# A change to a kernel

A Trainium2 kernel in Tile. Each change is traced through the code before it is run; then its result is given, and at the end why.

## The inputs

From the reference program:

~~~python
D_MODEL = 1024
BATCH = 1
SEQ = 256
DEPTH = 2
MLSTM_HEADS = 4
MLSTM_HEAD_DIM = D_MODEL // MLSTM_HEADS
MLSTM_WIDTH = MLSTM_HEADS * MLSTM_HEAD_DIM
MLSTM_CHUNK = 64
QK_CONV_WIDTH = 4
CONV_WIDTH = D_MODEL
SHORT_CONV_K = 3
D_FF = 3584
N_EXPERTS = 8
TOP_K = 2
N_DENSE = (DEPTH + 1) // 2
N_MOE = DEPTH // 2
ALPHA = (2 * DEPTH) ** 0.25
BETA = (8 * DEPTH) ** -0.25
LN_EPS = 1e-5
SPLIT_SIZES = (2 * MLSTM_WIDTH, MLSTM_WIDTH, MLSTM_WIDTH, MLSTM_HEADS, MLSTM_HEADS,
               CONV_WIDTH, CONV_WIDTH, CONV_WIDTH, D_MODEL, D_MODEL)
PROJ_WIDTH = sum(SPLIT_SIZES)
kernel_name = 'hybrid_mlstm_shortconv_moe_deepnorm'
_drawn_inputs = setup_inputs
def setup_inputs(seed: int = 0) -> dict:
    key = jax.random.key(seed)
    ks = jax.random.split(key, 20)
    f32 = jnp.float32
    nrm = lambda k, shape, scale: jax.random.normal(k, shape, f32) * scale
    D, H, W, Wc = D_MODEL, MLSTM_HEADS, MLSTM_WIDTH, CONV_WIDTH
    b_gates = jnp.concatenate(
        [nrm(ks[5], (DEPTH, H), 0.1),
         jnp.linspace(3.0, 6.0, H, dtype=f32)[None, :] + nrm(ks[6], (DEPTH, H), 0.1)], axis=-1)
    return {
        'x': nrm(ks[0], (BATCH, SEQ, D), 1.0),
        'c': nrm(ks[1], (BATCH, D), 1.0),
        'w_ada': nrm(ks[2], (DEPTH, D, 6 * D), 0.5 * D ** -0.5),
        'b_ada': nrm(ks[3], (DEPTH, 6 * D), 0.02),
        'w_in': nrm(ks[4], (DEPTH, D, PROJ_WIDTH), D ** -0.5),
        'b_gates': b_gates,
        'conv_qk': nrm(ks[7], (DEPTH, QK_CONV_WIDTH, 2 * W), QK_CONV_WIDTH ** -0.5),
        'hn_gain': 1.0 + nrm(ks[8], (DEPTH, W), 0.05),
        'conv_short': nrm(ks[9], (DEPTH, SHORT_CONV_K, Wc), SHORT_CONV_K ** -0.5),
        'w_out': nrm(ks[10], (DEPTH, D, D), BETA * D ** -0.5),
        'ln_g': 1.0 + nrm(ks[11], (DEPTH, 2, D), 0.05),
        'ln_b': nrm(ks[12], (DEPTH, 2, D), 0.02),
        'dense_w13': nrm(ks[13], (N_DENSE, D, 2 * D_FF), D ** -0.5),
        'dense_w2': nrm(ks[14], (N_DENSE, D_FF, D), BETA * D_FF ** -0.5),
        'w_router': nrm(ks[15], (N_MOE, D, N_EXPERTS), D ** -0.5),
        'moe_w13': nrm(ks[16], (N_MOE, N_EXPERTS, D, 2 * D_FF), D ** -0.5),
        'moe_w2': nrm(ks[17], (N_MOE, N_EXPERTS, D_FF, D), BETA * D_FF ** -0.5),
    }
def setup_inputs(seed=0):
    import zlib
    import numpy as np
    out = dict(_drawn_inputs(seed))
    spreads = {}
    factors = {'hn_gain': 3.098}
    for name, (base, spread) in spreads.items():
        noise = np.random.default_rng([zlib.crc32(name.encode()), seed]).standard_normal(out[name].shape)
        drawn = base * np.exp(spread * noise) if base else spread * noise
        out[name] = __import__('jax').numpy.asarray(drawn.astype(out[name].dtype))
    for name, factor in factors.items():
        out[name] = (out[name] * factor).astype(out[name].dtype)
    return out
~~~

## The kernel

This version passes the check below. Parts that the changes do not touch are left out, as marked.

~~~python
from collections import deque
from contextlib import ExitStack
import concourse.bass as bass
import concourse.tile as tile
from concourse import mybir
from concourse._compat import with_exitstack
from concourse.masks import make_identity
F32 = mybir.dt.float32
F32R = mybir.dt.float32r
BF = mybir.dt.bfloat16
I32 = mybir.dt.int32
AF = mybir.ActivationFunctionType
OP = mybir.AluOpType
AX = mybir.AxisListType
IN_ORDER = {mybir.EngineType.DVE, mybir.EngineType.Activation}
D = 1024
S = 256
H = 4
DH = 256
FF = 3584
NE = 8
KC = D // 128
STEPS = FF // 512
ALPHA = 4.0 ** 0.25
EPS = 1e-5
OFF = 1000.0
# ... lines 27 to 31 left out
LAST_STEPS = 2
NR = NE - 1
C_QK, C_V, C_O, C_IG, C_FG = 0, 2048, 3072, 4096, 4100
C_CB, C_CC, C_CX, C_GA, C_GB = 4104, 5128, 6152, 7176, 8200
SH_A, SC_A, G_A, SH_F, SC_F, G_F = range(6)
# ... lines 37 to 39 left out
def trunk(ctx: ExitStack, tc: tile.TileContext, x, c, w_ada, b_ada, w_in, w_gates, b_gates, conv_qk,
# ... lines 41 to 43 left out
    V, A, T, G = nc.vector, nc.scalar, nc.tensor, nc.gpsimd
    const = ctx.enter_context(tc.tile_pool(name="const", bufs=1))
    wts = ctx.enter_context(tc.tile_pool(name="wts", bufs=1))
    big = ctx.enter_context(tc.tile_pool(name="big", bufs=6))
    half = ctx.enter_context(tc.tile_pool(name="half", bufs=5))
    rows = ctx.enter_context(tc.tile_pool(name="rows", bufs=1))
    small = ctx.enter_context(tc.tile_pool(name="small", bufs=2))
    before_moe = ctx.enter_context(ExitStack())
    dense = before_moe.enter_context(tc.tile_pool(name="dense", bufs=1))
    psum = ctx.enter_context(tc.tile_pool(name="psum", bufs=8, space=bass.MemoryType.PSUM))
    def bank(shape=(128, 512), name="bank"):
        return psum.tile(list(shape), F32, tag="bank", name=name)
    def t8(name, dt=F32):
        return big.tile([128, KC, S], dt, tag="t8", name=name)
    def tok8(name, dt=F32):
        return big.tile([128, 2, D], dt, tag="t8", name=name)
    def h4(name, dt=F32, shape=(128, 4, S)):
        return half.tile(list(shape), dt, tag="h4", name=name)
    def bcast(src, n):
        return bass.AP(tensor=src.tensor, offset=src.offset, ap=[[0, 128], [1, n]])
    def split(hi, lo, src):
        A.copy(hi, src)
        V.tensor_tensor(lo, src, hi.bitcast(F32), op=OP.subtract)
# ... lines 67 to 73 left out
    ring("raw", [wts.tile([128, 2048], F32, name=f"raw{i}") for i in range(NRAW)])
# ... lines 75 to 83 left out
    def load(unit_):
        src, a = unit_[0:2]
        raw = turn("raw")
# ... lines 87 to 89 left out
    def convert(raw, later=False):
        a = raw.shape[1]
        hi = turn("hi").rearrange("p (a b) -> p a b", a=a)
        lo = turn("lo").rearrange("p (a b) -> p a b", a=a)
# ... lines 94 to 101 left out
    using = []
    def fits():
        live = [x[2] for x in loaded] + [x[3] for x in made if x[3]] + using
# ... lines 105 to 107 left out
        loaded.extend((h, unit_[2], loads[0]) for h in halves(load(unit_)))
# ... lines 109 to 115 left out
        V.tensor_tensor(lo, raw, hi.bitcast(F32), op=OP.subtract)
        return hi, lo, None, None
    def convert_ahead(n, least=0):
        while sum(x[0] is not None for x in made) < n or len(made) < least:
            load_ahead(1)
            if not loaded:
                break
            raw, kind, i = loaded.popleft()
            hl = (None, None) if kind == "plain" else convert(raw)
            made.append((*hl, None, None) if kind == "split" else (*hl, raw, i))
    def state():
        return [list(q) for q in (plan, loaded, made)], {k: t[0] for k, t in turns.items()}, loads[0]
    def restore(st):
        for q, old in zip((plan, loaded, made), st[0]):
            q.clear()
            q.extend(old)
        for k, n in st[1].items():
# ... lines 133 to 146 stand in the diff
        return [hl for _ in range(2) for hl in unit()]
    def cols(w, group, kind="split"):
        return [(w[:, group * 2 + kh, :], 4, kind) for kh in range(2)]
    def rows_of(w, u0, n=2, kind="split"):
        return [(w[:, u0 + u, :], 2, kind) for u in range(n)]
    def units_of(w):
        return w.rearrange("u p n -> p u n")
    def kview(w):
        return w.rearrange("(c p) n -> p c n", p=128)
    ident = const.tile([128, 128], F32, name="ident")
    make_identity(nc, ident)
    both = const.tile([128, 64], F32, name="both")
    V.tensor_tensor(both, ident[:, 0:64], ident[:, 64:128], op=OP.add)
    ones = const.tile([128, 128], F32, name="ones")
# ... lines 161 to 171 left out
        for d, src in srcs:
            nc.scalar.dma_start(r[d], src)
        pt = bank()
# ... lines 175 to 201 left out
    def ada_acc(l, s, hf, accs=None):
        c0 = s * D + hf * 512
        acc = accs or [dense.tile([128, 512], F32, tag=f"acc{i}", bufs=2 - i, name=f"acc{i}") for i in range(2)]
        for jh in range(2):
            raw = load((wada[l][:, (s * 2 + hf) * 2 + jh, :], 4))
# ... lines 207 to 216 left out
    def ada_col(l, s, dst, plus, hf, accs=None):
        acc = ada_acc(l, s, hf, accs)
# ... lines 219 to 227 left out
    def ada_row(l, s, dst, hf):
# ... lines 229 to 231 left out
        acc, = ada_acc(l, s, hf)
# ... lines 233 to 247 left out
        dst = small.tile([128, 8], F32, tag="adac", bufs=4, name="adac")
        tasks.extend([lambda hf=hf: ada_col(l, s, dst, plus, hf) for hf in range(2)])
        return dst
    def row_tasks(l, s):
        dst = (rows if s == G_F else dense).tile([128, D], F32, tag="g1", name="g1")
        tasks.extend([lambda hf=hf: ada_row(l, s, dst, hf) for hf in range(2)])
# ... lines 254 to 256 left out
        V.tensor_scalar(t, var, EPS, None, op0=OP.add)
        G.tensor_tensor(dst, t, neghalf, op=OP.pow)
# ... lines 259 to 267 left out
        def __init__(self, tb, y, xA, g1):
            self.tb, self.y, self.xA, self.g1 = tb, y, xA, g1
            self.r = h4("r", F32, (128, 2, 512))
            self.st = small.tile([128, 2, 6], F32, tag="st", name="st")
# ... lines 272 to 293 left out
        for tb in range(2):
# ... lines 295 to 301 left out
        V.tensor_tensor(Gc, g, sc1, op=OP.mult)
        V.tensor_tensor(Bc, b, sc1, op=OP.mult)
        V.tensor_tensor(Bc, Bc, sh, op=OP.add)
        return Gc, Bc
    def affine_tile(n, m):
        return small.tile([128, 512], F32, tag="hf", bufs=2, name="hf").rearrange("p (a b) -> p a b", a=n)[:, :, 0:m]
# ... lines 308 to 313 left out
        pt = bank((128, 4, 128))
        for cc in range(4):
# ... lines 316 to 320 left out
        for cc in range(4):
            ch = q * 4 + cc
            affine(t[:, cc], pt[:, cc], Gc[:, ch:ch + 1], Bc[:, ch:ch + 1], on_act)
        cs, s = slice(q * 4, q * 4 + 4), slice(tb * 128, tb * 128 + 128)
# ... lines 325 to 330 left out
        parts = list(unit())
# ... lines 332 to 358 left out
        for k2, (whi, wlo) in enumerate(unit()):
# ... lines 360 to 369 left out
        out_ = group_banks()
# ... lines 371 to 373 left out
    def passes(o, ahi, alo, whi, wlo, start, stop):
        T.matmul(o, ahi, whi, start=start, stop=False)
        T.matmul(o, alo, whi, start=False, stop=False)
        T.matmul(o, ahi, wlo, start=False, stop=stop)
    def proj_units(y, parts, k0, ahi, alo, start, stop):
        for tb in range(2):
# ... lines 380 to 395 left out
        for src, dst in ((slice(4, 8), slice(0, 4)), (slice(0, 4), slice(32, 36))):
# ... lines 397 to 409 left out
        A.activation(e, e, AF.Ln, bias=1.0)
        V.scalar_tensor_tensor(f, f, 0.0, e, op0=OP.min, op1=OP.subtract)
        V.tensor_tensor_scan(bb, ones[0:4, 0:1].to_broadcast([4, S]), f, 0.0, op0=OP.mult, op1=OP.add)
        V.tensor_tensor(r, r, bb, op=OP.subtract)
        V.tensor_tensor_scan(M, r, r, 0.0, op0=OP.max, op1=OP.max)
        V.tensor_tensor(e, bb, M, op=OP.add)
# ... lines 416 to 442 left out
        A.activation(W, W, AF.Exp, scale=-1.0)
        for d0 in (0, 256):
            G.affine_select(W[:, d0:d0 + 128], W[:, d0:d0 + 128], pattern=[[1, 128]], compare_op=OP.is_ge,
                            fill=0.0, base=0, channel_multiplier=-1)
        ps = bank()
# ... lines 448 to 456 left out
        for tb in range(2):
# ... lines 458 to 481 left out
        pt = bank((128, 2, S))
        for tb in range(2):
# ... lines 484 to 497 left out
        hi, lo = t8("h_hi", F32R), t8("h_lo", F32R)
# ... lines 499 to 541 left out
        lead[0] = AHEAD
# ... lines 543 to 615 left out
        lead[0] = 0
# ... lines 617 to 620 left out
        parts = two_units()
# ... lines 622 to 628 left out
    def ffn(norms, gb, Gc, Bc, l, g1):
        z = tok8("z")
        hi, lo = t8("h_hi", F32R), t8("h_lo", F32R)
        y = []
        def down(j, ghi, glo):
            if j == 0:
                y.extend([bank() for _ in range(2)] for _ in range(2))
            if j < STEPS - 1:
                for u in range(2):
                    for i, hl in enumerate(unit()):
                        proj_units(y, [hl], 2 * u + i, ghi, glo, j == 0 and u == 0 and i == 0, False)
            else:
                parts = two_units()
                convert_ahead(2)
                proj_units(y, parts, 0, ghi, glo, False, True)
        def up_tokens():
            s = h4("s", F32, (128, 2, 512))
            pas = {}
            def s_half(c0, tb, kh, parts):
# ... lines 648 to 650 left out
                for k in range(kh * 4, kh * 4 + 4):
                    whi, wlo = parts[k // 2]
# ... lines 653 to 661 left out
            ghi, glo = h4("g_hi", F32R), h4("g_lo", F32R)
# ... lines 663 to 673 left out
        for j in range(1, STEPS):
# ... lines 675 to 682 left out
            ghi, glo = h4("g_hi", F32R), h4("g_lo", F32R)
# ... lines 684 to 695 left out
    def moe(ctx, norms, gb, Gc, Bc, l, g1):
# ... lines 697 to 699 left out
        def h_out(tb, q, pt, on_act):
            for cc in range(4):
                ch = q * 4 + cc
# ... lines 703 to 712 left out
        for q in range(2):
            h_out(0, q, pts[q], True)
        ws = [next_half() for _ in range(2)]
        n1.out(z)
        before_moe.close()
        const = ctx.enter_context(tc.tile_pool(name="mconst", bufs=1))
        small = ctx.enter_context(tc.tile_pool(name="msmall", bufs=2))
        xgs = ctx.enter_context(tc.tile_pool(name="xgs", bufs=1))
        reorder("raw", [xgs.tile([128, 2048], F32, name=f"raw_moe{i}") for i in range(NRAW_MOE - NRAW - 1)]
# ... lines 722 to 734 stand in the diff
                        channel_multiplier=-1)
        ones_b = const.tile([128, 128], BF, name="ones_b")
        V.memset(ones_b, 1.0)
        lgT = small.tile([128, S], F32, tag="ss", bufs=4, name="lgT")[0:NE]
        def logits(tb):
            pl, ts = bank(), slice(tb * 128, tb * 128 + 128)
            for k in range(KC):
                T.matmul(pl[0:NE, 0:128], wr[:, k], hf[:, k, ts], start=k == 0, stop=k == KC - 1)
            return pl
        pls = [logits(0)]
        pts = [z_turned(1, z, q) for q in range(2)]
        made.append(low(*ws[0]))
        for q in range(2):
            h_out(1, q, pts[q], q == 0)
        A.copy(lgT[:, 0:128], pls[0][0:NE, 0:128])
# ... lines 750 to 752 left out
        pt = bank((128, 2, NE))
        for tb in range(2):
            T.transpose(pt[:, tb], lgT[:, tb * 128:tb * 128 + 128], ident[0:NE, 0:NE])
        def r8(name, n=NE, dt=F32):
            return const.tile([128, 2, n], dt, name=name)
# ... lines 758 to 769 left out
        V.tensor_tensor(mask, oh[0], oh[1], op=OP.add)
        pp = bank((128, 3, NE))
        for o, parts in ((2, ((ones_b, 0), (ones_b, 1))), (0, ((before, 0),)), (1, ((ones_b, 0), (before, 1)))):
            for i, (w, tb) in enumerate(parts):
                T.matmul(pp[:, o], w, mask[:, tb], start=i == 0, stop=i == len(parts) - 1)
        pos = r8("pos")
        V.scalar_tensor_tensor(pos, mask, -OFF, pp[:, 0:2], op0=OP.mult, op1=OP.add)
        gate = r8("gate")
        pos_r, gate_r = r8("pos_r", NR), r8("gate_r", NR)
        pos_x, gate_x = r8("pos_x", 1), r8("gate_x", 1)
        def col(t, e):
            return t[:, :, e:e + 1]
# ... lines 782 to 784 left out
        def order():
            key = const.tile([128, NR], F32, name="key")
            V.scalar_tensor_tensor(key, cnt[:, 0:NR], float(NE), iota8[:, 0, 0:NR], op0=OP.mult, op1=OP.subtract)
            above = const.tile([128, NR, NR], F32, name="above")
# ... lines 789 to 795 left out
            def ranked(src, dst):
                t = small.tile([128, NR, NR], F32, tag="rk", bufs=1, name="rk")
                V.tensor_tensor(t, sel_r, src[:, None, 0:NR].to_broadcast([128, NR, NR]), op=OP.mult)
                V.tensor_reduce(dst, t, axis=AX.X, op=OP.add)
# ... lines 800 to 802 left out
            cs = const.tile([128, NR], F32, name="cs")
# ... lines 804 to 815 left out
            for i, n in enumerate((5, 3)):
                V.tensor_scalar(few[:, i:i + 1], cs[:, NR - n:NR - n + 1], 64.0, None, op0=OP.is_gt)
            V.scalar_tensor_tensor(few[:, 0:1], few[:, 0:1], heavy, few[:, 1:2], op0=OP.mult, op1=OP.add)
            V.scalar_tensor_tensor(few[:, 0:1], light, 3.0, few[:, 0:1], op0=OP.mult, op1=OP.add)
            least = const.tile([128, 2], F32, name="least")
            V.tensor_scalar(least[:, 0:1], cs[:, 0:1], 160.0, None, op0=OP.is_le)
            V.tensor_scalar(least[:, 1:2], few[:, 0:1], 0.0, None, op0=OP.is_equal)
            V.tensor_tensor(least[:, 0:1], least[:, 0:1], least[:, 1:2], op=OP.mult)
            V.scalar_tensor_tensor(few[:, 0:1], few[:, 0:1], 1.0, least[:, 0:1], op0=OP.add, op1=OP.subtract)
            V.scalar_tensor_tensor(most, most, 6.0, few[:, 0:1], op0=OP.mult, op1=OP.add)
            V.tensor_copy(ints[:, NR:NE], most)
            for tb in range(2):
                ranked(pos[:, tb], pos_r[:, tb])
                ranked(gate[:, tb], gate_r[:, tb])
            for dst, src, o0, o6 in ((pos_x, pos_r, -128.0, -64.0), (gate_x, gate_r, 0.0, 0.0)):
                V.tensor_scalar(dst, col(src, 0), o0, heavy, op0=OP.add, op1=OP.mult)
# ... lines 832 to 851 stand in the diff
            Dm = small.tile([128, 2, len(blocks), 128], dt, tag="Dm", bufs=1, name="Dm")
            for tb in range(2):
                for i, pieces in enumerate(blocks):
                    w = 64 if narrow(pieces) else 128
# ... lines 856 to 863 stand in the diff
                for i2 in range(2):
                    ch = 2 * c2 + i2
                    pt = bank((128, 128))
                    for tb in range(2):
                        T.matmul(pt, z[:, tb, ch * 128:ch * 128 + 128], Dm[tb], start=tb == 0, stop=tb == 1)
                    affine(t[:, i2], pt, Gc[:, ch:ch + 1], Bc[:, ch:ch + 1], i2 == 0)
# ... lines 870 to 878 stand in the diff
                pt = bank((128, 2, n, 128))
                copy = A.copy if ch % 2 == 0 else V.tensor_copy
                for r in runs:
                    together = pair[r.start]
                    for o, h in enumerate((hhi, hlo)):
                        dst = pt[:, 0 if together else o, r].rearrange("p n s -> p (n s)")
                        for tb in range(2):
# ... lines 886 to 891 stand in the diff
                    for o in range(2):
                        copy(d[o][:, ch], pt[:, o, i])
# ... lines 894 to 901 stand in the diff
                    out_.append(Block(*d, pieces[0], left))
            return out_
        def back(block):
            pc, gc, slot = block
            pt = bank()
            for tb in range(2):
                t = small.tile([128, 128], F32, tag="Gt", bufs=1, name="Gt")
                V.tensor_scalar(t, slot, pc[:, tb], gc[:, tb], op0=OP.is_equal, op1=OP.mult)
                T.transpose(pt[:, tb * 128:tb * 128 + 128], t, ident)
            gs = small.tile([128, 1], F32, tag="gs", bufs=4, name="gs")
            V.tensor_reduce(gs, pt[:, 0:S], axis=AX.X, op=OP.add)
# ... lines 913 to 957 stand in the diff
                    V.tensor_tensor(dst, src, dst, op=OP.mult)
            return s
        def turned(xs, s):
            out_ = []
            for b, s_ in zip(xs, s):
                n = s_.shape[1] // 128
                pt = bank((128, n, 128))
                for cc in range(n):
                    T.transpose(pt[:, cc], s_[:, cc * 128:cc * 128 + 128], ident)
                if b.lo is None:
                    ghi, glo = small.tile([128, 2, 128], F32, tag="mg", bufs=3, name="mg")[:, 0:n], None
                    A.copy(ghi, pt)
                else:
                    ghi, glo = (small.tile([128, n, 128], F32R, tag=f"mg{p}", bufs=2, name=f"mg_{p}")
                                for p in ("hi", "lo"))
                    split(ghi, glo, pt)
# ... lines 974 to 1027 stand in the diff
        def last_norm():
            raw = turn("raw")
            g, b = raw[:, 0:D], raw[:, D:2 * D]
            nc.sync.dma_start(g, bcast(ln_g[l, 1], D))
            nc.sync.dma_start(b, bcast(ln_b[l, 1], D))
            for tb in range(2):
                st = small.tile([128, 2, 6], F32, tag="fst", name="fst")
                r = acc[:, tb].rearrange("p (a b) -> p a b", a=2)
                for hf_ in range(2):
                    stats(st, r, hf_)
                mv, rstd = mean_rstd(st)
                for hf_ in range(2):
                    hs = slice(hf_ * 512, hf_ * 512 + 512)
                    o = acc[:, tb, hs]
                    V.scalar_tensor_tensor(o, o, mv[:, 0:1], g[:, hs], op0=OP.subtract, op1=OP.mult)
                    V.scalar_tensor_tensor(o, o, rstd, b[:, hs], op0=OP.mult, op1=OP.add)
                    nc.sync.dma_start(out[0].rearrange("(t p) d -> p t d", p=128)[:, tb, hs], o)
        def dyn(w, e):
            return w[bass.ds(e, 1)].rearrange("o u p n -> p (o u) n")
        last = NE - 1
        class Expert:
            def __init__(self, w, xs, kind="split"):
                self.w, self.xs, self.kind = w, xs, kind
                self.ys, self.bk, self.s, self.g = [], [], None, None
        def part(ex, j, what):
# ... lines 1053 to 1076 stand in the diff
            for i, (ex, j) in enumerate(steps):
                ups = ["up"] if ex.kind == "plain" else ["up a", "up b"]
                out_.append((ex, j, ups[0]))
                if i:
                    out_.append((*steps[i - 1], "down"))
                out_ += [(ex, j, p) for p in ups[1:]]
            return out_ + [(*steps[-1], "down")]
        def run(parts, at):
            behind_ = []
# ... lines 1086 to 1092 stand in the diff
                part(ex, j, what)
                background()
                turn_all()
# ... lines 1096 to 1107 stand in the diff
        V.tensor_tensor(e2, m[1], m[0], op=OP.subtract)
        A.activation(e2, e2, AF.Exp)
        V.tensor_scalar(p[1], e2, 1.0, None, op0=OP.add)
        V.reciprocal(p[0], p[1])
        V.tensor_tensor(p[1], e2, p[0], op=OP.mult)
        for i in range(2):
            V.tensor_tensor(oh[i], oh[i], p[i].to_broadcast([128, 2, NE]), op=OP.mult)
        V.tensor_tensor(gate, oh[0], oh[1], op=OP.add)
        gate0 = r8("gate0")
        V.tensor_copy(gate0, gate)
        order()
        hhi, hlo = tok8("h_hi", F32R), tok8("h_lo", F32R)
        for tb in range(2):
            for q in range(2):
                pt = bank((128, 4, 128))
                for cc in range(4):
                    T.transpose(pt[:, cc], hf[:, q * 4 + cc, tb * 128:tb * 128 + 128], ident)
                ds = slice(q * 512, q * 512 + 512)
                split(hhi[:, tb, ds], hlo[:, tb, ds], pt.rearrange("p a b -> p (a b)"))
        acc = residual(z, *gb)
        regs = [nc.values_load(ints[0:1, r:r + 1], engines=[mybir.EngineType.SP], min_val=0, max_val=last)
                for r in range(NR)]
        w_r = [(dyn(moe_w13, r), dyn(moe_w2, r)) for r in regs]
        def ranked_block(r):
# ... lines 1132 to 1153 stand in the diff
        load_ahead(2 * NRAW_MOE)
        early = state()
        def rest_of_last():
            restore(early)
            e = Expert(e_last.w, e_last.xs)
            e.ys = list(e_last.ys)
            return e, LAST_STEPS, STEPS
        def ranked(x_0, x_6, narrow):
# ... lines 1162 to 1171 stand in the diff
                order__.append(p)
                while (p[2] == "down" or not n) and i < len(heavy_) and done * (len(light_) - 4) <= end * n:
                    order__.append(heavy_[i])
                    done, i = done + cost[i], i + 1
            order__ += heavy_[i:]
            assert [p[1:] for p in order__[0:2]] == [p[1:] for p in first] and order__[0][0] is ex[-1]
            def fetch(blocks, rs, dsts):
                got = gather([[(*ranked_block(r)[0:2], slots[2 if r >= NR - narrow else 0]) for r in b]
# ... lines 1180 to 1186 stand in the diff
                                              [x_pairs[:, i] for i in range(len(rs) // 2)])
            lead[0] = NHI_MOE
            plan.extend(u for p in order__[len(first):] for u in part_units(*p))
            run(order__, at)
            assert not plan and not made and not loaded
            last_norm()
        def general():
            e7 = rest_of_last()
            for q in (plan, loaded, made):
                q.clear()
            parts = parts_of(e7)
            plan.extend(u for p in parts for u in part_units(*p))
            run(parts, {})
            lead[0] = 0
            ctr = const.tile([128, 1], F32, name="ctr")
            V.memset(ctr, 0.0)
            V.memset(gate0[:, :, last:NE], 0.0)
            with tc.For_i(0, NE, 1) as e:
                one = small.tile([128, 2, NE], F32, tag="one", name="one")
                V.tensor_scalar(one, iota8, ctr, None, op0=OP.is_equal)
                pg = small.tile([128, 3, 2, 1], F32, tag="pg", name="pg")
                for i, src in enumerate((pos, gate0, gate)):
                    t = small.tile([128, 2, NE], F32, tag="one2", name="one2")
                    V.tensor_tensor(t, one, src, op=OP.mult)
# ... lines 1211 to 1234 stand in the diff
            else:
                with tc.If(choice < n + 1) as cond_:
                    ways[n]()
                with cond_.Else():
                    choose(n + 1)
        choose(0)
    def layer_units(w13, w2, parts=0):
        w13, w2 = units_of(w13), units_of(w2)
        out_, n = [], parts or STEPS
        for j in range(n + 1):
            a, b = (cols(w13, j), cols(w13, STEPS + j)) if j < n else ([], [])
            d = rows_of(w2, j * 2 - 2) if j else []
            out_ += a + d + b if parts else a + b + d
        return out_
# ... lines 1249 to 1261 left out
        parts = []
        for s, dst, plus in ((SH_A, sh0, 0.0), (SC_A, sc0, 1.0)):
# ... lines 1264 to 1269 left out
        V.tensor_scalar(xA, z, ALPHA, None, op0=OP.mult)
        return xA
    norms = None
    for l in range(2):
# ... lines 1274 to 1279 left out
        g1 = row_tasks(l, G_A)
# ... lines 1281 to 1293 left out
def _laid_out(inputs):
# ... lines 1295 to 1302 left out
    def up(w):
        n = w.shape[0]
        return w.reshape(n, 2, 4, 128, 2 * STEPS, 512).transpose(0, 4, 1, 3, 2, 5).reshape(n, 4 * STEPS, 128, 2048)
    def down(w):
        n = w.shape[0]
        return w.reshape(n, 2 * STEPS, 2, 128, D).transpose(0, 1, 3, 2, 4).reshape(n, 2 * STEPS, 128, 2048)
# ... lines 1309 to 1312 left out
def kernel(**inputs):
# ... lines 1314 to 1321 left out
    for name in _INS:
        a = _np.ascontiguousarray(inputs[name])
        arrays[f"in_{name}_dram"] = a
        args.append(nc.dram_tensor(f"in_{name}_dram", a.shape, _mybir.dt.from_np(a.dtype), kind="ExternalInput").ap())
    for i, (shape, dtype) in enumerate(_OUTS):
        dt = _mybir.dt.from_np(_np.dtype(dtype))
        args.append(nc.dram_tensor(f"out_{i}_dram", shape, dt, kind="ExternalOutput").ap())
# ... lines 1329 to 1333 left out
~~~

## The check

Each version is built for the chip and then run in the instruction-level simulator with its race detector on. The run must end, and the outputs must be finite and agree with the reference within bounds. A version can fail by a data race, a semaphore race, a deadlock, NaN or inf, wrong values, a read of memory that it has not written, or a refusal by the build. The simulator fills memory that was never written with NaN and refuses most reads of bytes that still belong to an earlier tile. Tile gives a tile its slot at its first write; tiles of one tag take their slots in the order in which the code first writes them, while other ready work may be reordered; a deadlock over slots is found when the kernel is built. The race detector takes semaphore waits and drains, with what follows from them, as order. Queue order serves between TensorE's matmuls and transposes, except in the row-tile case below; on another engine it does not order a compute instruction's write after an earlier compute instruction's read, whatever the distance. It also counts as data races, when nothing orders them, two engines on one PSUM bank and 32-partition quadrant, reads included; two matmuls from different row tiles of one tiling mode into one bank and quadrant; and two Pool instructions in which different Q7 cores both read or both write the same 16 partitions, the cores being counted from each operand's start partition. A wait on an engine's compute instruction covers its earlier compute instructions. Most reads of SBUF or PSUM bytes last written under another tensor's name are refused, padding included.

## Change 1, to the kernel above

~~~diff
--- before.py
+++ after.py
@@ -133,14 +133,14 @@
             turns[k][0] = n
         loads[0] = st[2]
     lead = [0]
-    def unit(parts=2, hold=False):
+    def unit(parts=2):
         for _ in range(2):
             convert_ahead(0, 1)
             w = made.popleft()
             if w[3]:
                 using.append(w[3])
             yield w[0:parts]
-            if w[3] and not hold:
+            if w[3]:
                 using.remove(w[3])
             convert_ahead(lead[0])
     def two_units():
@@ -722,13 +722,12 @@
                 + [big.tile([128, 2048], F32, tag="t8", name="raw_big")] + turns["raw"][1])
         iota8 = const.tile([128, 2, NE], F32, name="iota8")
         G.iota(iota8, pattern=[[0, 2], [1, NE]], base=0, channel_multiplier=0, allow_small_or_imprecise_dtypes=True)
-        slots = [const.tile([128, 128], F32, name=f"slots{i}") for i in range(4)]
+        slots = [const.tile([128, 128], F32, name=f"slots{i}") for i in range(3)]
         for i in range(2):
             G.iota(slots[i], pattern=[[1, 128]], base=128 * i - int(OFF), channel_multiplier=0,
                    allow_small_or_imprecise_dtypes=True)
-        for i, n in ((2, 64), (3, 32)):
-            G.iota(slots[i].rearrange("p (a b) -> p a b", b=n), pattern=[[0, 128 // n], [1, n]], base=-int(OFF),
-                   channel_multiplier=0, allow_small_or_imprecise_dtypes=True)
+        G.iota(slots[2].rearrange("p (a b) -> p a b", b=64), pattern=[[0, 2], [1, 64]], base=-int(OFF),
+               channel_multiplier=0, allow_small_or_imprecise_dtypes=True)
         before = const.tile([128, 128], BF, name="before")
         V.memset(before, 1.0)
         G.affine_select(before, before, pattern=[[1, 128]], compare_op=OP.is_gt, fill=0.0, base=0,
@@ -832,20 +831,17 @@
                 t = small.tile([128, 2, 1], F32, tag="px", name="px")
                 V.tensor_scalar(t, col(src, NR - 1), o6, light, op0=OP.add, op1=OP.mult)
                 V.tensor_tensor(dst, dst, t, op=OP.add)
-        bits, sets = deque(), {}
-        def xset(odd):
-            odd %= 2
-            if odd not in sets:
-                t = (big.tile([128, 2, KC, 128], F32R, tag="t8", name="x_parts1") if odd else
-                     xgs.tile([128, 2, KC, 128], F32R, name="x_parts0"))
-                sets[odd] = t[:, 0], t[:, 1]
-            return sets[odd]
+        bits = deque()
+        x_parts = xgs.tile([128, 2, KC, 128], F32R, name="x_parts")
         class Block:
             def __init__(self, hi, lo, place, ready=None):
-                self.hi, self.lo, self.place, self.ready = hi, lo, place, ready
-                self.tiles, self.side = 128 // hi.shape[-1], lo is None
-            def fewer(self, n, slot):
-                return Block(self.hi[:, :, 0:n], None, (*self.place[0:2], slot), self.ready)
+                self.hi, self.lo, self.places, self.ready = hi, lo, [place], ready
+                self.side = lo is None
+        class Tall:
+            side = False
+            def __init__(self, x, places, ready):
+                self.x, self.places, self.ready, self.n = x, places, ready, x.shape[-1]
+                self.in_bank = 512 // self.n
         def narrow(pieces):
             return pieces[0][2] is slots[2]
         def places(blocks, dt):
@@ -856,8 +852,8 @@
                     for c, (pc, gc, slot) in enumerate(pieces):
                         V.tensor_scalar(Dm[:, tb, i, c * w:c * w + w], slot[:, 0:w], pc[:, tb], None, op0=OP.is_equal)
             return [Dm[:, tb].rearrange("p n s -> p (n s)") for tb in range(2)]
-        def gather_z(block, odd):
-            Dm, (hi, lo) = places([[block]], F32), xset(odd)
+        def gather_z(block):
+            Dm, hi, lo = places([[block]], F32), x_parts[:, 0], x_parts[:, 1]
             for c2 in range(KC // 2):
                 t = affine_tile(2, 128)
                 cs = slice(2 * c2, 2 * c2 + 2)
@@ -870,9 +866,9 @@
                 split(hi[:, cs], lo[:, cs], t)
             return Block(hi, lo, block)
         def gather(blocks, dsts, spread=True):
-            n, left = len(blocks), [KC]
+            n, left, whole = len(blocks), [KC], len(dsts) < len(blocks)
             Dm = places(blocks, F32R)
-            pair = [narrow(pieces) for pieces in blocks]
+            pair = [whole or narrow(pieces) for pieces in blocks]
             runs = [slice(0, n)] if len(set(pair)) == 1 else [slice(i, i + 1) for i in range(n)]
             def channel(ch):
                 left[0] -= 1
@@ -886,6 +882,9 @@
                             T.matmul(dst, h[:, tb, ch * 128:ch * 128 + 128], Dm[tb][:, r.start * 128:r.stop * 128],
                                      start=tb == 0 and not (together and o), stop=tb == 1 and not (together and not o))
                 for i, d in enumerate(dsts):
+                    if whole:
+                        copy(d[:, ch], pt[:, 0].rearrange("p n s -> p (n s)"))
+                        continue
                     if pair[i]:
                         copy(d[:, ch], pt[:, 0, i])
                         continue
@@ -894,8 +893,8 @@
             bits.extend([lambda ch=ch: channel(ch) for ch in range(KC)])
             if not spread:
                 bits_left(0)
-            out_ = []
-            for pieces, d in zip(blocks, dsts):
+            out_ = [left] if whole else []
+            for pieces, d in zip(blocks, () if whole else dsts):
                 if narrow(pieces):
                     out_ += [Block(d[:, :, c * 64:c * 64 + 64], None, pc, left) for c, pc in enumerate(pieces)]
                 else:
@@ -913,45 +912,49 @@
             DT = small.tile([128, S], F32, tag="DT", bufs=3, name="DT")
             V.tensor_scalar(DT, pt[:, 0:S], 0.0, None, op0=OP.is_gt)
             return gs, DT
-        def side_by_side(b, o, act, w, start, stop):
-            p, n = 128 // b.tiles, w.shape[1] // b.tiles
-            for c in range(b.tiles):
-                T.matmul(o[c * p:c * p + p, 0:n], act, w[:, c * n:c * n + n], start=start, stop=stop)
+        def side_by_side(o, act, w, start, stop):
+            n = w.shape[1] // 2
+            for c in range(2):
+                T.matmul(o[c * 64:c * 64 + 64, 0:n], act, w[:, c * n:c * n + n], start=start, stop=stop)
         def activations(b):
             if b.side:
-                return small.tile([128, 256], F32, tag="ss", bufs=4, name="ss")[:, 0:512 // b.tiles]
+                return small.tile([128, 256], F32, tag="ss", bufs=4, name="ss")
             return small.tile([128, 512], F32, tag="ms", bufs=2, name="ms")
-        def over_halves(xs, n, wide, side):
-            both_ = len({b.side for b in xs}) > 1
-            kept = []
-            for i, (whi, wlo, raw) in enumerate(w for _ in range(n) for w in unit(3, both_)):
-                kept.append(raw)
-                if not xs[0].side:
-                    wide(i, whi, wlo)
-                elif not both_:
-                    side(i, raw)
-            if both_:
-                for i, raw in enumerate(kept):
-                    side(i, raw)
-                using.clear()
-                convert_ahead(lead[0])
         def up(xs, s):
             first = s is None
             s = [activations(b) for b in xs] if first else s
             srcs = [bank() for _ in xs]
-            def wide(k2, whi, wlo):
+            for k2, w in enumerate(w for _ in range(2) for w in unit(3)):
+                whi, wlo, raw = w
                 for b, src in zip(xs, srcs):
-                    for kk in range(0 if b.side else 2):
+                    for kk in range(2):
                         k = k2 * 2 + kk
-                        passes(src, b.hi[:, k], b.lo[:, k], whi[:, kk], wlo[:, kk], k == 0, k == KC - 1)
-            def side(k2, raw):
-                for b, src in zip(xs, srcs):
-                    for kk in range(2 if b.side else 0):
-                        k = k2 * 2 + kk
-                        side_by_side(b, src, b.hi[:, k], raw[:, kk], k == 0, k == KC - 1)
-            over_halves(xs, 2, wide, side)
+                        if b.side:
+                            side_by_side(src, b.hi[:, k], raw[:, kk], k == 0, k == KC - 1)
+                        else:
+                            passes(src, b.hi[:, k], b.lo[:, k], whi[:, kk], wlo[:, kk], k == 0, k == KC - 1)
             for src, dst in zip(srcs, s):
                 src = src[:, 0:dst.shape[1]]
+                if first:
+                    A.activation(dst, src, AF.Silu)
+                else:
+                    V.tensor_tensor(dst, src, dst, op=OP.mult)
+            return s
+        def next_tall(n):
+            s_ring.rotate(1)
+            return s_ring[0][:, :, 0:n]
+        def up_tall(x, s):
+            first, n = s is None, x.n
+            s = next_tall(n) if first else s
+            srcs = [bank() for _ in range(2)]
+            for k2, w in enumerate(w for _ in range(2) for w in unit(3)):
+                for kk in range(2):
+                    k = k2 * 2 + kk
+                    for f in range(4):
+                        T.matmul(srcs[f // 2][:, f % 2 * n:f % 2 * n + n], w[2][:, kk, f * 128:f * 128 + 128], x.x[:, k],
+                                 start=k == 0 and f % 2 == 0, stop=k == KC - 1, skip_group_check=True)
+            for i, src in enumerate(srcs):
+                dst, src = s[:, 2 * i:2 * i + 2], src[:, 0:2 * n].rearrange("p (a n) -> p a n", a=2)
                 if first:
                     A.activation(dst, src, AF.Silu)
                 else:
@@ -974,54 +977,71 @@
                 out_.append((ghi, glo))
             return out_
         def ybanks(xs):
+            if isinstance(xs[0], Tall):
+                return [ywide + [bank() for _ in range(-(-KC // xs[0].in_bank) - 2)]]
             return [bank() if b.side else ywide if b is xs[0] else [bank(), bank()] for b in xs]
+        def a_bit():
+            if bits:
+                bits.popleft()()
         def down(xs, j, ys, gs_):
-            def ends(cc):
-                return j == 0 and cc == 0, j == STEPS - 1 and cc == 3
-            def a_bit():
-                if bits:
-                    bits.popleft()()
-            def wide(cc, whi, wlo):
-                for b, y, (ghi, glo) in zip(xs, ys, gs_):
-                    for hf_ in range(0 if b.side else 2):
+            for cc, w in enumerate(w for _ in range(2) for w in unit(3)):
+                whi, wlo, raw = w
+                ends = j == 0 and cc == 0, j == STEPS - 1 and cc == 3
+                for b, y, (g, glo) in zip(xs, ys, gs_):
+                    if b.side:
+                        side_by_side(y, g[:, cc % 2, cc // 2 * 64:cc // 2 * 64 + 64], raw[:, 0], *ends)
+                        continue
+                    for hf_ in range(2):
                         hs = slice(hf_ * 512, hf_ * 512 + 512)
-                        passes(y[hf_], ghi[:, cc], glo[:, cc], whi[:, 0, hs], wlo[:, 0, hs], *ends(cc))
+                        passes(y[hf_], g[:, cc], glo[:, cc], whi[:, 0, hs], wlo[:, 0, hs], *ends)
                 a_bit()
-            def side(cc, raw):
-                for b, y, (g, _) in zip(xs, ys, gs_):
-                    if b.side:
-                        n, p = g.shape[1], 128 // b.tiles
-                        side_by_side(b, y, g[:, cc % n, cc // n * p:cc // n * p + p], raw[:, 0], *ends(cc))
-                if xs[0].side:
-                    a_bit()
-            over_halves(xs, 2, wide, side)
+        def down_tall(x, j, ys, g):
+            for cc, w in enumerate(w for _ in range(2) for w in unit(3)):
+                for d in range(KC):
+                    i = d % x.in_bank
+                    T.matmul(ys[d // x.in_bank][:, i * x.n:i * x.n + x.n], w[2][:, 0, d * 128:d * 128 + 128], g[:, cc],
+                             start=j == 0 and cc == 0 and i == 0, stop=j == STEPS - 1 and cc == 3,
+                             skip_group_check=True)
+                a_bit()
         def next_ys():
             ys_ring.rotate(1)
             return ys_ring[0]
+        def add(ys, DT, tb, ps, side=False):
+            pos_ = [bank() for _ in range(2)]
+            for hf_, po in enumerate(pos_):
+                p = slice(hf_ * 64, hf_ * 64 + 64) if side else ps
+                T.matmul(po, DT[p, tb * 128:tb * 128 + 128], ys[p, 0 if side else hf_], start=True, stop=True)
+            for hf_, po in enumerate(pos_):
+                a = acc[:, tb, hf_ * 512:hf_ * 512 + 512]
+                V.tensor_tensor(a, po, a, op=OP.add)
         def combine(b, y, gs, DT):
             ys = next_ys()
-            n = 1024 // b.tiles
-            if b.tiles == 4:
-                G.memset(ys, 0.0)
-            for c in range(2 if b.tiles < 4 else 4):
-                cs = slice(c * 512, c * 512 + 512) if b.tiles == 1 else slice(0, n)
-                ps = slice(c * 32, c * 32 + 32) if b.tiles == 4 else slice(0, 128)
-                src = y[c] if b.tiles == 1 else y[ps, cs]
-                dst = ys[ps, c * n // 512, c * n % 512:c * n % 512 + n] if b.tiles == 4 else ys[:, c]
-                if b.tiles == 2 and c:
-                    continue
-                g1_ = {1: g1, 2: g1_parts[:, 0], 4: g1_parts[:, 1]}[b.tiles][ps, cs]
-                V.scalar_tensor_tensor(dst, src, gs[ps], g1_, op0=OP.mult, op1=OP.mult)
-            def add(tb):
-                pos_ = [bank() for _ in range(2)]
-                for hf_, po in enumerate(pos_):
-                    ps = slice(hf_ * 64, hf_ * 64 + 64) if b.tiles == 2 else slice(0, 128)
-                    T.matmul(po, DT[ps, tb * 128:tb * 128 + 128], ys[ps, 0 if b.tiles == 2 else hf_], start=True,
-                             stop=True)
-                for hf_, po in enumerate(pos_):
-                    a = acc[:, tb, hf_ * 512:hf_ * 512 + 512]
-                    V.tensor_tensor(a, po, a, op=OP.add)
-            bits.extend([lambda tb=tb: add(tb) for tb in range(2)])
+            for c in range(1 if b.side else 2):
+                V.scalar_tensor_tensor(ys[:, c], y if b.side else y[c], gs,
+                                       g1_halves if b.side else g1[:, c * 512:c * 512 + 512], op0=OP.mult, op1=OP.mult)
+            bits.extend([lambda tb=tb: add(ys, DT, tb, slice(0, 128), b.side) for tb in range(2)])
+        def combine_tall(x, y, bk):
+            n = x.n
+            yt = [next_tall(n) for _ in range(2)]
+            for i, o in enumerate(y):
+                d0, d1 = i * x.in_bank, min(KC, i * x.in_bank + x.in_bank)
+                while d0 < d1:
+                    e = min(d1, d0 // 4 * 4 + 4)
+                    o0 = d0 % x.in_bank * n
+                    A.copy(yt[d0 // 4][:, d0 % 4:d0 % 4 + e - d0],
+                           o[:, o0:o0 + (e - d0) * n].rearrange("p (a n) -> p a n", n=n))
+                    d0 = e
+            def turn_half(ys, gs, s0, m, hf_):
+                pt = bank((128, 4, 128))
+                for cc in range(4):
+                    T.transpose(pt[0:m, cc], yt[hf_][:, cc, s0:s0 + m], ident)
+                V.scalar_tensor_tensor(ys[0:m, hf_], pt[0:m].rearrange("p a n -> p (a n)"), gs[0:m],
+                                       g1[0:m, hf_ * 512:hf_ * 512 + 512], op0=OP.mult, op1=OP.mult)
+            for i, (gs, DT) in enumerate(bk):
+                ys, s0 = next_ys(), i * 128
+                m = min(128, n - s0)
+                bits.extend([lambda ys=ys, gs=gs, s0=s0, m=m, hf_=hf_: turn_half(ys, gs, s0, m, hf_) for hf_ in range(2)])
+                bits.extend([lambda ys=ys, DT=DT, tb=tb, m=m: add(ys, DT, tb, slice(0, m)) for tb in range(2)])
         def bits_left(n):
             while len(bits) > n:
                 bits.popleft()()
@@ -1053,24 +1073,31 @@
             if what == "down":
                 if j == 0:
                     ex.ys = ybanks(ex.xs)
-                down(ex.xs, j, ex.ys, ex.g)
+                if ex.kind == "tall":
+                    down_tall(ex.xs[0], j, ex.ys[0], ex.g)
+                else:
+                    down(ex.xs, j, ex.ys, ex.g)
                 if j == STEPS - 1:
                     for b, y, bk in zip(ex.xs, ex.ys, ex.bk):
                         bits_left(2)
-                        combine(b, y, *bk)
+                        if ex.kind == "tall":
+                            combine_tall(b, y, bk)
+                        else:
+                            combine(b, y, *bk[0])
                 return
             for b in ex.xs:
                 while b.ready and b.ready[0]:
                     bits.popleft()()
+            up_, xs = (up_tall, ex.xs[0]) if ex.kind == "tall" else (up, ex.xs)
             if what in ("up", "up a"):
-                ex.s = up(ex.xs, None)
+                ex.s = up_(xs, None)
             if what in ("up", "up b"):
-                ex.s_done = up(ex.xs, ex.s)
+                ex.s_done = up_(xs, ex.s)
         def part_units(ex, j, what):
-            w13, w2 = ex.w
-            return ((cols(w13, j, ex.kind) if what in ("up", "up a") else [])
-                    + (cols(w13, STEPS + j, ex.kind) if what in ("up", "up b") else [])
-                    + (rows_of(w2, j * 2, 2, ex.kind) if what == "down" else []))
+            (w13, w2), kind = ex.w, "split" if ex.kind == "split" else "plain"
+            return ((cols(w13, j, kind) if what in ("up", "up a") else [])
+                    + (cols(w13, STEPS + j, kind) if what in ("up", "up b") else [])
+                    + (rows_of(w2, j * 2, 2, kind) if what == "down" else []))
         def parts_of(*runs):
             steps = [(ex, j) for ex, j0, j1 in runs for j in range(j0, j1)]
             out_ = []
@@ -1086,7 +1113,7 @@
             def turn_all():
                 while behind_:
                     e, _, s = behind_.pop(0)
-                    e.g = turned(e.xs, s)
+                    e.g = s if e.kind == "tall" else turned(e.xs, s)
             for ex, j, what in parts:
                 if what == "down" and any(e is ex and i == j for e, i, _ in behind_):
                     turn_all()
@@ -1096,12 +1123,12 @@
                 if what in ("up", "up b"):
                     behind_.append((ex, j, ex.s_done))
                     if j == STEPS - 3:
-                        ex.bk = [back(b.place) for b in ex.xs]
+                        ex.bk = [[back(p) for p in b.places] for b in ex.xs]
                     if (ex, j) in at:
                         at[ex, j]()
             turn_all()
             bits_left(0)
-        x_last = [gather_z((col(pos, last), col(gate, last), slots[0]), 0)]
+        x_last = [gather_z((col(pos, last), col(gate, last), slots[0]))]
         convert_ahead(NHI_MOE)
         lead[0] = NHI_MOE
         order_.close()
@@ -1132,22 +1159,28 @@
             return col(pos_r, r), col(gate_r, r), slots[0]
         def first_and_last():
             return gather([[ranked_block(0)], [(pos_x, gate_x, slots[2]), (*ranked_block(NR - 1)[0:2], slots[2])]],
-                          [xset(1), x_pair])
-        x_pair = h4("x_pair", F32, (128, KC, 128))
-        g1_parts = h4("g1_parts", F32, (128, 2, 512))
+                          [x_first])
+        def tall(n):
+            return [Tall(x_first[:, :, 0:n], [ranked_block(0), (pos_x, gate_x, slots[0])][0:-(-n // 128)], ready[0])]
+        def few_slots(i):
+            place = [(pos_x, gate_x, slots[2]), (*ranked_block(NR - 1)[0:2], slots[2])][i]
+            return Block(x_first[:, :, 128 + i * 64:192 + i * 64], None, place, ready[0])
+        x_first = big.tile([128, KC, 256], F32, tag="t8", name="x_first")
+        g1_halves = h4("g1_halves", F32, (128, 512))
+        s_ring = deque(h4("s_tall", F32, (128, 4, S)) for _ in range(2))
+        for t in s_ring:
+            G.memset(t[:, 0, 0:1], 0.0)
         ys_ring = deque(h4("ys", F32, (128, 2, 512)) for _ in range(2))
         for t in ys_ring:
             G.memset(t[:, 0, 0:1], 0.0)
-        for i, p in ((0, 64), (1, 32)):
-            for c in range(128 // p):
-                ps, n = slice(c * p, c * p + p), 8 * p
-                A.copy(g1_parts[ps, i, 0:n], g1[ps, c * n:c * n + n])
+        for c in range(2):
+            A.copy(g1_halves[c * 64:c * 64 + 64], g1[c * 64:c * 64 + 64, c * 512:c * 512 + 512])
         x_pairs = big.tile([128, 2, KC, 128], F32, tag="t8", name="x_pairs")
         G.memset(x_pairs[:, 0, 0, 0:1], 0.0)
-        x_first = []
+        ready = []
         ywide = [bank() for _ in range(2)]
         e_last = Expert((units_of(moe_w13[last]), units_of(moe_w2[last])), x_last)
-        run(parts_of((e_last, 0, LAST_STEPS)), {(e_last, 0): lambda: x_first.extend(first_and_last())})
+        run(parts_of((e_last, 0, LAST_STEPS)), {(e_last, 0): lambda: ready.extend(first_and_last())})
         first = [(Expert(w_r[NR - 1], [], "plain"), 0, "up"), (e_last, LAST_STEPS, "up a")]
         plan.extend(u for p in first for u in part_units(*p))
         convert_ahead(NHI_MOE)
@@ -1162,10 +1195,10 @@
             e7 = rest_of_last()
             xs = [x_0] + [[] for _ in range(NR - 2)] + [x_6]
             ex = [Expert(w, x, "plain" if r >= NR - narrow else "split") for r, (w, x) in enumerate(zip(w_r, xs))]
-            ex[0].kind = "both" if len(x_0) > 1 else "split"
+            ex[0].kind = "tall"
             heavy_ = parts_of(e7, *((e, 0, STEPS) for e in ex[:NR - narrow]))
             light_ = parts_of(*((e, 0, STEPS) for e in ex[:NR - narrow - 1:-1]))
-            cost = [3 if len(e.xs) == 2 else 1 for e, _, _ in heavy_]
+            cost = [3 if e.kind == "tall" else 1 for e, _, _ in heavy_]
             end = sum(cost) if narrow > 1 else sum(c for c, p in zip(cost, heavy_) if p[0] in (e7[0], ex[0]))
             order__, done, i = [], 0, 0
             for n, p in enumerate(light_):
@@ -1180,7 +1213,8 @@
                               for b in blocks], dsts)
                 for r, x in zip(rs, got):
                     ex[r].xs.append(x)
-            at = {(ex[r], 2): lambda r=r: fetch([[r + 1]], [r + 1], [xset(r)]) for r in range(NR - narrow - 1)}
+            at = {(ex[r], STEPS - 1 if r else 2): lambda r=r: fetch([[r + 1]], [r + 1], [(x_parts[:, 0], x_parts[:, 1])])
+                  for r in range(NR - narrow - 1)}
             rs = list(range(NR - 2, NR - narrow - 1, -1))
             if rs:
                 at[ex[-1], 2] = lambda: fetch([rs[i:i + 2] for i in range(0, len(rs), 2)], rs,
@@ -1211,24 +1245,23 @@
                     V.tensor_reduce(pg[:, i], t, axis=AX.X, op=OP.add)
                 V.tensor_scalar(ctr, ctr, 1.0, None, op0=OP.add)
                 bls = [(pg[:, 0], pg[:, 1 + i], slots[i]) for i in range(2)]
-                xs = gather([[bl] for bl in bls], [xset(i) for i in range(2)], False)
-                ex = Expert((dyn(moe_w13, e), dyn(moe_w2, e)), xs)
+                xs = [Tall(x_first, bls, *gather([[bl] for bl in bls], [x_first], False))]
+                ex = Expert((dyn(moe_w13, e), dyn(moe_w2, e)), xs, "tall")
                 parts = [(ex, j, p) for j in range(STEPS) for p in ("up a", "up b", "down")]
                 plan.extend(u for p in parts for u in part_units(*p))
                 for _, j, p in parts:
                     if p == "down":
-                        ex.g = turned(xs, ex.s_done)
+                        ex.g = ex.s_done
                     if (j, p) == (STEPS - 1, "down"):
-                        ex.bk = [back(bl) for bl in bls]
+                        ex.bk = [[back(bl) for bl in bls]]
                     part(ex, j, p)
                 bits_left(0)
             last_norm()
-        x0, xx, x6 = x_first
         choice = nc.values_load(ints[0:1, NR:NE], min_val=0, max_val=9)
-        ways = [lambda: ranked([x0, xx.fewer(32, slots[3])], [x6], 5),
-                lambda: ranked([x0, xx], [x6], 5), lambda: ranked([x0, xx], [x6], 3),
-                lambda: ranked([x0, xx], [x6], 1), lambda: ranked([x0], [x6], 3),
-                lambda: ranked([x0], [xx, x6], 1), general]
+        x6 = few_slots(1)
+        ways = [lambda: ranked(tall(160), [x6], 5), lambda: ranked(tall(192), [x6], 5),
+                lambda: ranked(tall(192), [x6], 3), lambda: ranked(tall(192), [x6], 1),
+                lambda: ranked(tall(128), [x6], 3), lambda: ranked(tall(128), [few_slots(0), x6], 1), general]
         def choose(n):
             if n == len(ways) - 1:
                 ways[n]()
~~~

### Trace

1. The hunks in order.
- `unit`: `hold` is gone; a raw half leaves `using` after its yield.
- `slots`: three tiles, the 32-wide one is dropped.
- `xset` becomes one `x_parts` in `xgs`; new class `Tall` with `in_bank = 512 // n`.
- `gather_z` writes `x_parts`; `gather` gains `whole`, which copies hi+lo summed into one F32 tile.
- `side_by_side` is fixed at two column tiles; new `up_tall`, `down_tall` (tag `bank`, `skip_group_check=True`), `next_tall`, `combine_tall`, shared `add`.
- `part`, `part_units`, `run`: kind "tall", plain weights, `bk` nested.
- New tiles: `x_first` (tag `t8`, F32 [128,8,256]), `g1_halves`, two `s_tall`, two `ys` (tag `h4`); `x_pair` and `g1_parts` go.
- `ranked`: rank 0 is tall; `at` fetches into `x_parts` at step 2 (r=0) or 6.
- `general` and `ways` use `Tall`.

2. Slots of tag `h4`, `bufs=5`. Before: `x_pair`, `g1_parts`, two `ys`, four tiles. After: `g1_halves`, two `s_tall`, two `ys`, five tiles, all first written before `run` and read inside the branches. Does a sixth `h4` tile live on past this point? The `Norm.r` tiles feed `n1.out(z)`, which comes earlier; `hf` and `residual` are made in lines left out. `affine_tile` uses `small`. The printed lines give five of five. Tag `t8`: `x_first` (8 KiB per partition) replaces `x_parts1` (2·8·128·4 = 8 KiB), so the count is unchanged: `raw_big`, `hhi`, `hlo`, `acc`, `x_pairs`, `x_first`. Its first write is `channel(0)`, popped in the first `down`, after the `x_pairs` memset, as it was for `x_parts1`.

3. Whole gather. n=2, one destination, `pair` = [True, True], one run. `dst = pt[:, 0, 0:2]`, 256 columns. Flags over (o, tb): (0,0) start, (0,1) and (1,0) neither, (1,1) stop. `copy(d[:, ch], ...)` writes all 256 columns of `x_first[:, ch]`, F32 from PSUM. `Dm` block 1 is filled by two 64-wide pieces. The return is `[left]`, so `ready[0]` is the counter. Columns: 0..127 rank 0, 128..191 `pos_x` slots 0..63, 192..255 rank 6, matching `few_slots(0)` and `few_slots(1)`. All eight channels are emitted by bits in the downs of j=0 and j=1, four each.

4. `up_tall`, n=192. `srcs[0]` takes f=0 at columns 0..191 and f=1 at 192..383. `start` is set only at k=0 with f even. Can the second group lose its sum? The Trainium skill page "PSUM — Partial Sum Buffer" states that `first_mm` clears the bits of the whole bank on the quadrants written, and that a later group on disjoint columns overwrites where bits are clear. f=0 comes first, writes 128 partitions, and f=1 at k=0 overwrites; k=1..7 add. lhsT is `raw[:, kk, f*128:...]` [128,128] F32, rhs `x.x[:, k]` F32 [128,192]; the half is [128,2,512]. The read `src[:, 0:2n]` covers only written columns. For n=256, 512 columns fill the bank exactly.

5. `down_tall` and banks. n=160: `in_bank` 3, ceil(8/3)=3 banks, one beyond `ywide`; d=7 lands at bank 2, columns 160..319. n=192 and 256: `in_bank` 2, four banks. n=128: `in_bank` 4, no extra bank. `start` is at j=0, cc=0, i=0, the first write into each bank. Live at n=192: four held, one side `y` of the light expert, and transient two for `srcs` or `add`, plus one for `channel`: eight at most, each freed by a reader that needs no further bank. With `[few_slots(0), x6]` two side banks go with n=128, fewer still.

6. The `s_ring` order. `parts_of` gives up a(j), down(j-1), up b(j). Ring [A,B]: up a(0) rotates to B; up b(0) multiplies in place; `turn_all` sets `e.g` = B after the part that follows up b(0), before down(0); up a(1) takes A. down(0) reads B. up a(2) takes B after down(0) is written in the code; down(1) reads A. Is `e.g` overwritten early? `behind_` gains step 1 only after up b(1), later than down(0). `combine_tall` takes both buffers after down(6); no later tall step exists in `ranked`. In `general` the loop body ends with `bits_left(0)`.

7. `combine_tall`, n=160. Bank 0: d 0..2 to `yt[0][:, 0:3]`. Bank 1: d=3, e=4, o0=0, to `yt[0][:, 3:4]`; then d=4, e=6, o0=160, to `yt[1][:, 0:2]`. Bank 2: d 6..7, o0=0, to `yt[1][:, 2:4]`. All eight chunks are written. `turn_half` i=1: s0=128, m=32; in [128,32], out `pt[0:32, cc]` [32,128]. The vector op has one PSUM input; `gs[0:32]` and `g1[0:32]` both start at partition 0. `add` contracts over `slice(0, m)` and reads only the rows `ys[0:m]` just written, so the dropped memset of `ys` is not missed. The place `(pos_x, gate_x, slots[0])` matches slot values 0..127; rows from m up are unused. For n=128 only one place remains.

8. The `ys` ring has two buffers, and the tall combine takes both and writes them late, through eight bits. Could the next `combine` write one before its adds are emitted? Bits order: turn, turn, add, add for buffer P, then the same for Q. `bits_left(2)` before the next `combine` leaves at most Q's two adds, and `next_ys` returns P, whose adds are out. A second block in the same part again calls `bits_left(2)`, which pops Q's adds first. In the other direction, two adds of an earlier combine may be pending when `combine_tall` runs; the queue emits them before the turns. With n=128 one buffer is taken, and a following direct `combine` takes the other. FIFO order closes each case.

9. `ywide` reuse. The `A.copy` evacuations are emitted at once in `combine_tall`, ahead of rank 1's down(0); Tile orders the two engines on one tensor's bank. Rank 0's down(0) follows e7's combine, since `parts_of` places down(e7,6) after up a(ex0,0).

10. One `x_parts` for e7 and ranks 1.. . e7's last read is up b(e7,6), before rank 0 starts; the fetch at (ex0,2) is later. For r≥1 the fetch fires after up b(r,6), the last read of the old contents. The next heavy part, up a(r+1,0), finds `xs` appended and runs `while b.ready and b.ready[0]`, popping all channels first. `Dm` (`bufs=1`): with narrow=5 or 3 the light fetch at (ex[-1],2) may meet pending channels of another gather; its `Dm` write then waits on matmuls on TensorE that come later in the code. Each down pops four bits and the spacing was already of this kind at step 2; by the cost count (sum 57 for narrow=5) light part 4 is reached near e7's first steps, long before (ex0,2).

11. `unit` without `hold`: every consumer reads `raw` before the generator resumes. In `general`, `x_parts` is unused after e7, `x_first` is rewritten whole, and `bk` is set before down(6).

12. Weighing. No printed line yields a certain fault. Possible ones: a slot deadlock at five of five `h4` tiles or eight banks, and a refusal of interleaved groups, which `skip_group_check=True` addresses. The riskiest new access is the start-less second group in a shared bank, closed by `start=k == 0 and f % 2 == 0` and `i == 0`. The forecast is a pass.

Verdict before the run: it passes the check (chance of passing: 66 in 100).

### Result

The version passed the check.

## Why change 1 passed

A near version deadlocked:

~~~text
DeadlockException: Deadlock detected!
Tile s_tall_42116 (needed by I-42038, BassTileLoopBlock from kernel.py::1232) is waiting for a slot of tag 'h4' of pool 'half' (bufs=5); only 3 of that tag's slots are held (by g1_halves_8077, ys_8078, ys_8079), but this control-flow block can't start until as many are free as its body uses.
If the tiles on a line above must be live at the same time, raise bufs= for their tag or give some of them another tag.
  line 1356, in kernel: with _tile.TileContext(nc) as tc:
~~~

From that version to this one (the hunks that bear on the fault; 2 others are left out):

~~~diff
--- before.py
+++ after.py
@@ -941,7 +941,10 @@
                     V.tensor_tensor(dst, src, dst, op=OP.mult)
             return s
+        def next_tall(n):
+            s_ring.rotate(1)
+            return s_ring[0][:, :, 0:n]
         def up_tall(x, s):
             first, n = s is None, x.n
-            s = h4("s_tall", F32, (128, 4, n)) if first else s
+            s = next_tall(n) if first else s
             srcs = [bank() for _ in range(2)]
             for k2, w in enumerate(w for _ in range(2) for w in unit(3)):
@@ -1020,5 +1023,5 @@
         def combine_tall(x, y, bk):
             n = x.n
-            yt = [h4("y_tall", F32, (128, 4, n)) for _ in range(2)]
+            yt = [next_tall(n) for _ in range(2)]
             for i, o in enumerate(y):
                 d0, d1 = i * x.in_bank, min(KC, i * x.in_bank + x.in_bank)
@@ -1165,4 +1168,7 @@
         x_first = big.tile([128, KC, 256], F32, tag="t8", name="x_first")
         g1_halves = h4("g1_halves", F32, (128, 512))
+        s_ring = deque(h4("s_tall", F32, (128, 4, S)) for _ in range(2))
+        for t in s_ring:
+            G.memset(t[:, 0, 0:1], 0.0)
         ys_ring = deque(h4("ys", F32, (128, 2, 512)) for _ in range(2))
         for t in ys_ring:
~~~

The tightest place is tag `h4` of pool `half`, `bufs=5`. The tall path needs [128, 4, n] buffers inside the control-flow blocks, in `up_tall` and in `combine_tall`.

The near version called `h4("s_tall", ...)` and `h4("y_tall", ...)` inside those blocks. The deciding rule is, as the message puts it for this loop block, that it can't start until as many slots are free as its body uses. `g1_halves_8077`, `ys_8078` and `ys_8079` held three of five, leaving two. The body of the loop block, the one printed `tc.For_i`, in `general`, makes nine such calls a trip: one `s_tall` in each of the seven steps and two `y_tall`. The message prints no count for the body.

This version allocates `s_ring` once outside the blocks, pins both slots with `G.memset(t[:, 0, 0:1], 0.0)`, and hands them out through `next_tall`. With `g1_halves` and two `ys` that is five of five, and the printed branch and loop bodies request no `h4` tile. Two buffers suffice in `ranked` because `parts_of` writes up a(j), down(j-1), up b(j), and `combine_tall` takes both only after the last `down_tall`; in `general` each step writes up a, up b, down.

The shared banks hold through `start=k == 0 and f % 2 == 0` and `i == 0`, as the Trainium skill page "PSUM — Partial Sum Buffer" prescribes. On the chip: not run.

The trace in hindsight. Steps 2 and 6 decided it: five of five `h4` tiles first written before `run`, and the ring order. The trace never stated the block-entry rule and ranked the shared bank above the slots as the riskiest place.

Step 1 is false in listing the two `ys` as new tiles: `ys_ring` stands in the diff as unchanged lines, and step 2 counts it before the change. Step 5's terms, four held, one side bank, two transient and one for `channel`, do add up to eight, but they leave out the `pt` banks of `back`, `turned` and `turn_half`, so the sum does not show "eight at most". Step 10's sum 57 recounts: 15 + 63 = 78 for narrow=5 before rank 1, 99 in all.

Step 2 rested on left-out lines (`hf`, `residual`). The pass settles the slot and bank doubts for the build.

To carry over. When a change adds tiles of a shared tag inside an `If` or `For_i` body, count the slots held by tiles that live across the block against `bufs`; tiles first written before the block take their slots there.
